# A change to a kernel

A Trainium2 kernel in raw Bass. Each change is traced through the code before it is run; then its result is given, and at the end why.

## The inputs

From the reference program:

~~~python
D_MODEL = 1024
BATCH = 1
SEQ = 1024
DEPTH = 1
DEC_BATCH = 8
DEC_SEQ = 1
PAST_LEN = 4096
PAGE_SIZE = 128
D_CONV = 512
CONV_W = 3
N_HEADS = 8
Q_LORA = 384
KV_LORA = 256
NOPE_DIM = 64
ROPE_DIM = 32
V_DIM = 64
QK_DIM = NOPE_DIM + ROPE_DIM
ROPE_BASE = 10000.0
ATTN_SCALE = QK_DIM ** -0.5
Q_BLOCK = 128
N_GROUPS = 4
EXP_PER_GROUP = 8
N_EXPERTS = N_GROUPS * EXP_PER_GROUP
TOP_K = 2
D_EXPERT = 512
MOE_BLOCK = 128
DN_ALPHA = (2 * DEPTH) ** 0.25
DN_BETA = (8 * DEPTH) ** -0.25
LN_EPS = 1e-5
RMS_EPS = 1e-6
_IN_SPLITS = (D_CONV, 2 * D_CONV, 3 * D_CONV, 3 * D_CONV + Q_LORA,
              3 * D_CONV + Q_LORA + KV_LORA, 3 * D_CONV + Q_LORA + KV_LORA + ROPE_DIM,
              3 * D_CONV + Q_LORA + KV_LORA + ROPE_DIM + D_MODEL)
IN_COLS = 3 * D_CONV + Q_LORA + KV_LORA + ROPE_DIM + 2 * D_MODEL
kernel_name = 'hybrid_conv_mla_hmoe_step'
~~~

The reference program's inputs, by name, type and shape:

~~~text
x_prompt: float32 [1, 1024, 1024]
x_sample: float32 [8, 1, 1024]
cache_ckv: float32 [1, 320, 128, 256]
cache_krope: float32 [1, 320, 128, 32]
state_conv: float32 [1, 8, 2, 512]
page_table: int32 [8, 32]
w_in: float32 [1, 1024, 4256]
conv_w: float32 [1, 3, 512]
q_norm_g: float32 [1, 384]
w_uq: float32 [1, 384, 768]
kv_norm_g: float32 [1, 256]
w_uk: float32 [1, 256, 8, 64]
w_uv: float32 [1, 256, 8, 64]
w_br_conv: float32 [1, 512, 1024]
w_br_attn: float32 [1, 512, 1024]
w_o: float32 [1, 1024, 1024]
ln1_g: float32 [1, 1024]
ln1_b: float32 [1, 1024]
router_w_group: float32 [1, 1024, 4]
router_b_group: float32 [1, 4]
router_w_expert: float32 [1, 1024, 32]
router_b_expert: float32 [1, 32]
w_gate: float32 [1, 32, 1024, 512]
w_up: float32 [1, 32, 1024, 512]
w_down: float32 [1, 32, 512, 1024]
ln2_g: float32 [1, 1024]
ln2_b: float32 [1, 1024]
~~~

## The kernel

This version passes the check below. Parts that the changes do not touch are left out, as marked.

~~~python
from contextlib import ExitStack
import numpy as np
import concourse.bass as bass
from concourse import mybir
F32 = mybir.dt.float32
I32 = mybir.dt.int32
U32 = mybir.dt.uint32
ALU = mybir.AluOpType
ACT = mybir.ActivationFunctionType
AX_X = mybir.AxisListType.X
ds = bass.ds
P = 128
D = 1024
SEQ = 1024
NS = 8
T = SEQ + NS
NT = SEQ // P + 1
KD = D // P
DC = 512
NH = 8
QL_ = 384
CL = 256
NOPE, ROPE, VD = 64, 32, 64
# ... lines 24 to 28 left out
NLD = NPG // RT
# ... lines 30 to 32 left out
NE = NG * EG
FE = 512
ALPHA = 2.0 ** 0.25
LN_EPS, RMS_EPS = 1e-5, 1e-6
NOVER = (2 * T - 1) // P
NBLK = NE + NOVER
# ... lines 39 to 50 left out
        self.eng, self.sem, self.base, self.n = eng, sem, 0, 0
    def link(self, ins):
        self.n += 1
        ins.then_inc(self.sem, 1)
        self.eng.wait_ge(self.sem, self.base + self.n)
# ... lines 56 to 61 left out
def build(nc, a):
    ctx = ExitStack()
    with ctx:
        def sem(name):
            return ctx.enter_context(nc.semaphore(name))
        arena = ctx.enter_context(nc.sbuf_tensor("arena", [P, 53200], F32))
        psum = ctx.enter_context(nc.psum_tensor("psum", [P, 8, 512], F32))
        ctx.enter_context(nc.allow_non_contiguous_dma(reason="small vectors laid out over partitions"))
        def at(off, *shape):
            n = int(np.prod(shape))
            v = arena[:, off:off + n]
            if len(shape) == 2:
                v = v.rearrange("p (a b) -> p a b", b=shape[1])
            if len(shape) == 3:
                v = v.rearrange("p (a b c) -> p a b c", b=shape[1], c=shape[2])
            return v
        class Zone:
            def __init__(self, lo, hi):
                self.o, self.hi = lo, hi
            def __call__(self, *shape):
                v = at(self.o, *shape)
                self.o += int(np.prod(shape))
                assert self.o <= self.hi, (self.o, self.hi)
                return v
        Z0, Z1, Z2, Z3, Z4, END = 0, 9216, 17472, 25664, 50240, 53200
# ... lines 87 to 155 left out
        mT = at(Z1, KD, T)
        wo_sb = at(Z2, KD, D)
        z = Zone(HALF_W, Z4)
        xr = z(3, D)
        ln_t = z(2, D)
        ln1g, ln1b = z(D), z(D)
        hT = z(2, KD, P)
# ... lines 163 to 170 stand in the diff
        act_t = z(FE)
        hid = z(2, FE)
# ... lines 173 to 182 stand in the diff
        fin = h_sb
        ln2g, ln2b = at(oh_at, D), at(oh_at + D, D)
        z = Zone(Z4, END)
        ident = z(P)
# ... lines 187 to 226 left out
        wts, p_sum = z(2, NT), z(NT)
        d_f, slot_of = z(2, NT), z(2, NT)
        tok_i, tok_f = z(NT), z(NT)
# ... lines 230 to 235 stand in the diff
        x_ld = [sem(f"x_ld{i}") for i in range(3)]
        xt_done = sem("xt_done")
        xt_act, xt_dve = sem("xt_act"), sem("xt_dve")
# ... lines 239 to 255 left out
        wgate_ld = [sem(f"wgate_ld{i}") for i in range(4)]
# ... lines 257 to 285 left out
        ln1_ld = sem("ln1_ld")
        wo_done, r_dve, var_dve, sd_act = sem("wo_done"), sem("r_dve"), sem("var_dve"), sem("sd_act")
        h_dve, h_out = sem("h_dve"), sem("h_out")
# ... lines 289 to 295 stand in the diff
        th_done, th_act, d_done, y_act, y_dve = sem("th_done"), sem("th_act"), sem("d_done"), sem("y_act"), sem("y_dve")
        rows_out, sums_whole = sem("rows_out"), sem("sums_whole")
        xg_clear = sem("xg_clear")
        ow_ld, ox_ld, ov_out = sem("ow_ld"), sem("ox_ld"), sem("ov_out")
        wt_rdy, ws_done, ws_dve = sem("wt_rdy"), sem("ws_done"), sem("ws_dve")
# ... lines 301 to 304 left out
        ah_act, ah_out = sem("ah_act"), [sem("ah_out0"), sem("ah_out1")]
        gates = nc.dram_tensor("gates", (KD, 2, P, T), F32).ap()
        h_rows = nc.dram_tensor("h_rows", (T, D), F32).ap()
        rec_rows = nc.dram_tensor("rec_rows", (NH * (SEQ // P), P), F32).ap()
        sums = nc.dram_tensor("sums", (T + P, D), F32).ap()
        block = ctx.enter_context(nc.Block())
        NQ = SEQ // P
        FB = 2
        def fill_ps(rows=P, lo=0):
# ... lines 314 to 323 left out
            return 3 * hh + b + (6 + 18 * (p - 1) + 11 if p else 0)
        def fills_before(i, k):
            return (PRE if i or k >= 0 else 0) + sum(map(sum, PAIR_FILLS[:i])) + sum(PAIR_FILLS[i][:max(k, 0)])
# ... lines 327 to 332 stand in the diff
        def slot_of_fill(m):
            n = m - PRE_FILLS
            if n < 0:
                return (-1, 0)
            b, n = divmod(n, sum(FILLS))
# ... lines 338 to 348 left out
        def bset(s, rows=P, lo=0):
            return psum[lo:lo + rows, 3 * s:3 * s + 3, 0:SP3]
        @block.sync
        def _(sp):
# ... lines 353 to 382 left out
            def load_gate(p, s):
                col = (C_GC, C_GA)[s % 2] + (2 * p + s // 2) * P
                sp.dma_start(wring[:, s, :, :], w_in[:, :, col:col + P]).then_inc(wgate_ld[s], 16)
# ... lines 386 to 423 left out
            for hh in range(2):
                one = rec_rows.rearrange("(c h i) q -> h c (i q)", h=2, i=NQ)[hh]
                sp.dma_start(rec_all[VD * hh:VD * (hh + 1)], one.partition_broadcast(VD)).then_inc(rec_ld, 16)
# ... lines 427 to 432 left out
            def load_branch(j, par):
                for g, w in enumerate((w_bc, w_ba)):
                    sp.dma_start(wring[:, 2 * par + g, 0:4, :], w[:, :, ds(j * P, P)]).then_inc(wgate_ld[2 * par + g], 16)
                    sp.dma_start(gate_in[:, 2 * par + g, :], gates[ds(j, 1), g, :, :].rearrange("a p n -> (a p) n")).then_inc(gate_ld[2 * par + g], 16)
# ... lines 437 to 459 left out
            sp.dma_start(ln1b, a["ln1_b"][0].partition_broadcast(P)).then_inc(ln1_ld, 16)
            sp.dma_start(w_r[:, :, 0:NG], rw("router_w_group")).then_inc(ln1_ld, 16)
# ... lines 462 to 476 stand in the diff
                if t + 3 < NT:
                    load_residual(t + 3)
            sp.wait_ge(lg_done, NT)
# ... lines 480 to 490 stand in the diff
                with sp.Fori(0, NOVER) as o:
                    on = sp.value_load(ov_on[0:1, ds(o, 1)].bitcast(I32), min_val=0, max_val=1)
# ... lines 493 to 500 stand in the diff
                r = rows_of(t)
                sp.dma_start(fin[0:r, t, :], sums[t * P:t * P + r, :]).then_inc(f_ld[t], 16)
# ... lines 503 to 506 left out
            sp.wait_ge(h_out, 16 * NT)
# ... lines 508 to 516 left out
        def _(pool):
            pool.memset(ident, 0.0).then_inc(pool_const, 1)
# ... lines 519 to 539 left out
            pool.dma_start(pt_i.bitcast(I32), a["page_table"].rearrange("b (g q) -> q (b g)", q=RT)).then_inc(idx_i, 16)
            pool.memset(sel, 1.0).then_inc(pool_sel, 1)
            pool.iota(row_i.bitcast(I32), pattern=[[0, 1]], base=0, channel_multiplier=1).then_inc(pool_sel, 1)
            pool.wait_ge(pool_sel, 1)
            RW = P // RT
            pool.affine_select(out=sel, in_=sel, compare_op=ALU.is_ge, fill=0.0, base=0, pattern=[[1, P]], channel_multiplier=-RW).then_inc(pool_sel, 1)
            pool.wait_ge(pool_sel, 3)
            pool.affine_select(out=sel, in_=sel, compare_op=ALU.is_ge, fill=0.0, base=RW - 1, pattern=[[-1, P]], channel_multiplier=RW).then_inc(pool_sel, 1)
# ... lines 548 to 550 left out
            def load_cache(b):
                for g in range(NLD):
                    off = bass.IndirectOffsetOnAxis(ap=cache_idx[:, b * NLD + g:b * NLD + g + 1].bitcast(U32), axis=0)
                    pool.indirect_dma_start(kn[b % 2][:, g, :, :].rearrange("p r c -> p (r c)"), None, ckv_rows, off).then_inc(kn_ld[b % 2][g], 16)
                    pool.indirect_dma_start(kr_in[b % 2][:, g, :], None, kr_rows, off).then_inc(kn_ld[b % 2][g], 16)
# ... lines 556 to 569 left out
            pool.wait_ge(m_dve, KD)
            for v, c in ((m1, 0.0), (m2, 0.0), (m12, 0.0), (cum[:, 0, :], 0.0), (gx, 0.0), (lg, -3e38)):
# ... lines 572 to 601 stand in the diff
                for o in range(NOVER):
                    with pool.If(pool.value_load(ov_on[0:1, o:o + 1].bitcast(I32), min_val=0, max_val=1)):
                        if o > 0:
                            pool.wait_ge(te_done, NE + o)
                        gather_block(NE + o, 0, ox_ld)
                        pool.wait_ge(y_act, NE + o + 1)
                        add_rows(NE + o, 0, ov_out)
# ... lines 609 to 611 left out
            for t in range(NT):
                v = fin[0:rows_of(t), t, :]
                pool.wait_ge(g_dve, t + 1)
                pool.tensor_tensor(v, v, ln2b[0:rows_of(t)], ALU.add).then_inc(f_pool, 1)
        @block.tensor
        def _(pe):
            mm = nc.tensor.matmul
# ... lines 619 to 644 left out
            for n in range(NPRE):
# ... lines 646 to 658 left out
                if n == SUM_KV + 2:
                    pe.wait_ge(pool_sel, 4)
                    pe.wait_ge(idx_f, 1)
                    mm(psum[:, 7, 0:NS * NLD], sel, pt_f, start=True, stop=True).then_inc(idx_done, 1)
# ... lines 663 to 920 left out
            with pe.Fori(0, KD // 2) as i:
                for par in range(2):
                    j = 2 * i + par
                    for g, (src, free) in enumerate(((convT, yc_dve), (oT, ya_dve))):
                        pe.wait_ge(wgate_ld[2 * par + g], 16 * (NH // 2) + 16 * i + 16)
# ... lines 926 to 961 left out
            mm(psum[:, 0, 0:NT * NE], tri, every(m12), start=True, stop=False)
            mm(psum[:, 0, 0:NT * NE], ones, every(cum[:, 0:NT, :]), start=False, stop=True)
            mm(psum[:, 1, 0:NE], ones, cum[:, NT, :], start=True, stop=True).then_inc(pos_done, 1)
            for n in range(2 * NT):
                r = rows_of(n % NT)
# ... lines 967 to 988 stand in the diff
                for n in range(2 * NT):
# ... lines 990 to 1031 stand in the diff
                with pe.Fori(0, NOVER) as o:
                    on = pe.value_load(ov_on[0:1, ds(o, 1)].bitcast(I32), min_val=0, max_val=1)
                    with pe.If(on):
                        pe.wait_ge(ox_ld, 16 * o + 16)
                        pe.wait_ge(y_act, NE + o)
# ... lines 1037 to 1048 stand in the diff
                r = rows_of(t)
                act.wait_ge(xt_done, 2 * t + 1)
                nc.scalar.copy(xT[:, 0:4, t * P:t * P + r],
                               psum[:, 2 * (t % 2), :].rearrange("p (k n) -> p k n", n=P)[:, :, 0:r]).then_inc(xt_act, 1)
            for k, dsts in enumerate((((0, ckvT[:, 0, :]), (1, ckvT[:, 1, :])), ((4, cqT[:, 0, :]), (5, cqT[:, 1, :]), (6, cqT[:, 2, :])))):
                for n, dst in dsts:
                    act.wait_ge(proj_done, n + 1)
                    nc.scalar.copy(third(dst), bset(n % 2)).then_inc(setev[n % 2], 1)
                act.wait_ge(setev[1], (SUM_KV, SUM_Q)[k] // 2 + 1)
                nc.scalar.activation(rs[:, k, :], rs[:, k, :], ACT.Sqrt).then_inc(std_ready, 1)
            for t in range(NT):
                r = rows_of(t)
                if t < NQ:
                    act.wait_ge(v_done, t + 1)
                    nc.scalar.copy(v_sb[:, t, :, :], psum[:, t % 2, :].rearrange("p (h d) -> p h d", d=VD)).then_inc(v_act, 1)
# ... lines 1064 to 1066 left out
                nc.scalar.copy(nat[0:r, t % 2, :], psum[0:r, 6 + t % 2, 0:CL + ROPE]).then_inc(nat_ev, 1)
            def gates_left(p, lo, hi):
                for j in range(3 * 4):
                    if lo <= KD * j + KD - 1 < hi:
# ... lines 1071 to 1075 left out
                        nc.scalar.copy(gate_st[s % 2][:, b * SP3:(b + 1) * SP3], psum[:, GB + n % 3, 0:SP3]).then_inc(chunk_act, 1)
            def q_left(p, hh, b):
# ... lines 1078 to 1081 left out
                nc.scalar.copy(qT[:, hh, b * SP3:(b + 1) * SP3], psum[:, GB + n % 3, 0:SP3]).then_inc(chunk_act, 1)
            def k_left(p):
                act.wait_ge(k_done, p + 1)
                nc.scalar.copy(kT[0:NOPE, 0, :], scores_ps(0)[0:NOPE]).then_inc(k_act, 1)
# ... lines 1086 to 1092 left out
            def turned_left(p, i, hh):
                act.wait_ge(pt_done, 2 * (NQ * p + i) + hh + 1)
                w = min((i + 1) * P, 512)
                nc.scalar.copy(probT[:, hh, 0:w // P, :].rearrange("p k n -> p (k n)"), psum[:, 2 * hh, 0:w]).then_inc(pt_act, 1)
# ... lines 1097 to 1141 left out
            def rope_turned(b, half):
                act.wait_ge(krt_done, 2 * b + half + 1)
                nc.scalar.copy(krt_s[:, half, :], psum[:, 5, :]).then_inc(krt_act, 1)
# ... lines 1145 to 1148 left out
            def probs_left(b):
                act.wait_ge(spt_done, b + 1)
                nc.scalar.copy(s_probT[:, 0:4, :, :].rearrange("p g q h -> p (g q h)"), psum[:, 6, :]).then_inc(spt_left, 1)
# ... lines 1152 to 1180 left out
            nc.scalar.activation(c_w[0:NS], c_dif[0:NS], ACT.Exp, scale=SCALE).then_inc(small_left, 1)
            act.wait_ge(ue_done, 1)
            nc.scalar.copy(uend_nat[0:10, :], psum[0:10, 1, :]).then_inc(ue_ev, 1)
            with act.Fori(0, KD // 2) as i:
                for par in range(2):
                    for g in range(2):
                        act.wait_ge(gate_ld[2 * par + g], GATE_BASE[2 * par + g] + 16 * i + 16)
                        nc.scalar.activation(gate_in[:, 2 * par + g, :], gate_in[:, 2 * par + g, :], ACT.Sigmoid).then_inc(sg_act, 1)
            for t in range(NT):
# ... lines 1190 to 1195 left out
                for n in range(2):
                    ins = nc.scalar.copy(hT[:, t % 2, 4 * n:4 * n + 4, 0:r], psum[:, 4 + n, :].rearrange("p (k n) -> p k n", n=P)[:, :, 0:r])
                ins.then_inc(ht_act, 1)
                if t >= 2:
                    act.wait_ge(ah_out[t % 2], 16 * (t // 2))
                nc.scalar.mul(ah[0:r, t % 2, :], h_sb[0:r, t, :], ALPHA).then_inc(ah_act, 1)
                act.wait_ge(ah_act, t + 1)
# ... lines 1203 to 1245 stand in the diff
                    on = act.value_load(ov_on[0:1, ds(o, 1)].bitcast(I32), min_val=0, max_val=1)
                    with act.If(on):
                        act.wait_ge(te_done, NE + o + 1)
                        rows_turned(0, (0, 1)).then_inc(te_act, 1)
                        act.wait_ge(g_done, NE + o + 1)
                        gate_sig().then_inc(gs_act, 1)
                        act.wait_ge(th_done, NE + o + 1)
                        hidden_turned(0).then_inc(th_act, 1)
                        act.wait_ge(d_done, NE + o + 1)
                        act.wait_ge(ov_out, 16 * o)
                        weighted(NE + o, 0, 0)
                        weighted(NE + o, 0, 1).then_inc(y_act, 1)
            for t in range(NT):
# ... lines 1259 to 1263 left out
                nc.scalar.activation(v, v, ACT.Identity, bias=rsm[0:r, t % 2, 3:4], scale=rsm[0:r, t % 2, 2:3]).then_inc(n_act, 1)
        @block.vector
        def _(dve):
            chain = Chain(dve, dve_chain)
            link = chain.link
            tt, stt = nc.vector.tensor_tensor, nc.vector.scalar_tensor_tensor
# ... lines 1270 to 1284 left out
            for k, (xs, g, n, width, at_step) in enumerate(((ckvT, kvg, 2, CL, SUM_KV), (cqT, qg, 3, QL_, SUM_Q))):
                if k == 1:
# ... lines 1287 to 1293 left out
                    nc.vector.tensor_copy(pt_f, pt_i.bitcast(I32)).then_inc(idx_f, 1)
                    for c in range(3):
                        if c == 2:
                            dve.wait_ge(idx_done, 1)
                            nc.vector.tensor_scalar(cache_idx.bitcast(I32), psum[:, 7, 0:NS * NLD], float(P // RT), row_f, ALU.mult, ALU.add).then_inc(idx_ready, 1)
# ... lines 1299 to 1301 left out
                nc.vector.tensor_scalar(third(rs[:, k, :]), bset(1), 1.0 / width, RMS_EPS, ALU.mult, ALU.add).then_inc(setev[1], 1)
# ... lines 1303 to 1475 left out
            with dve.Fori(0, KD // 2) as i:
                chain.enter(i, 0)
                for par in range(2):
# ... lines 1479 to 1487 left out
                    tt(mT[:, ds(j, 1), :].rearrange("p a n -> p (a n)"), gate_in[:, 2 * par, :], gate_in[:, 2 * par + 1, :], ALU.add).then_inc(m_dve, 1)
# ... lines 1489 to 1494 left out
            ts = nc.vector.tensor_scalar
# ... lines 1496 to 1500 left out
            def norm1(t):
# ... lines 1502 to 1505 left out
                stt(out=v, in0=xr[0:r, t % 3, :], scalar=ALPHA, in1=psum[0:r, 2 * s:2 * s + 2, :].rearrange("p b n -> p (b n)"), op0=ALU.mult, op1=ALU.add).then_inc(r_dve, 1)
# ... lines 1507 to 1512 left out
                tt(h_sb[0:r, t, :], v, ln1b[0:r], ALU.add).then_inc(h_dve, 1)
            def choose(t):
# ... lines 1515 to 1518 left out
                tt(le[0:r], let, r_bias[0:r, NG:NG + NE], ALU.add).then_inc(lg_dve, 1)
# ... lines 1520 to 1532 left out
                link(tt(m12[0:r, t, :], m1[0:r, t, :], m2[0:r, t, :], ALU.add))
                tt(cum[:, t + 1, :], cum[:, t, :], m12[:, t, :], ALU.add).then_inc(sel_dve, 1)
# ... lines 1535 to 1537 left out
            for t in range(1, NT):
                norm1(t)
# ... lines 1540 to 1549 stand in the diff
                link(nc.vector.tensor_copy(ob[:, 1 - cur, 0:step], ob[:, cur, 0:step]))
                link(tt(ob[:, 1 - cur, step:NE], ob[:, cur, step:NE], ob[:, cur, 0:NE - step], ALU.add))
# ... lines 1552 to 1563 stand in the diff
                link(nc.vector.tensor_reduce(d_f[:, k, :], r_t, AX_X, ALU.add))
            link(nc.vector.tensor_copy(slot_of.bitcast(I32), d_f))
            link(ts(row_i2.bitcast(I32), slot_of.bitcast(I32), P - 1, None, ALU.bitwise_and))
            link(ts(blk_i.bitcast(I32), slot_of.bitcast(I32), 7, None, ALU.logical_shift_right))
            link(nc.vector.tensor_copy(row_f2, row_i2.bitcast(I32)))
            link(nc.vector.tensor_copy(blk_f, blk_i.bitcast(I32)))
            wide = lambda v, c: v.rearrange("p k (t o) -> p (k t) o", o=1).broadcast_to([P, 2 * NT, c])
# ... lines 1571 to 1574 left out
            for n in range(0, 2 * NT, OH):
                tt(oh_row[:, n:n + OH, :], iota_f.rearrange("p (o c) -> p o c", o=1).broadcast_to([P, OH, P]),
                   wide(row_f2, P)[:, n:n + OH, :], ALU.is_equal).then_inc(oh_dve, 1)
            over_o = lambda v: v.rearrange("p (o e) -> p o e", o=1).broadcast_to([P, NOVER, NE])
            link(tt(o_cmp, over_o(total), iota_f[:, 0:NOVER].rearrange("p (o e) -> p o e", e=1).broadcast_to([P, NOVER, NE]), ALU.is_le))
            link(nc.vector.tensor_reduce(ov_f, o_cmp, AX_X, ALU.add))
# ... lines 1581 to 1586 stand in the diff
            dve.wait_ge(gx_act, 1)
            e2 = gx[:, :, NG:NG + 1].rearrange("p t o -> p (t o)")
            link(nc.vector.tensor_reduce(p_sum, gx[:, :, 0:NG], AX_X, ALU.add))
            link(ts(wts[:, 0, :], e2, 1.0, None, ALU.add))
            link(tt(wts[:, 0, :], wts[:, 0, :], p_sum, ALU.mult))
# ... lines 1592 to 1633 stand in the diff
                    on = dve.value_load(ov_on[0:1, ds(o, 1)].bitcast(I32), min_val=0, max_val=1)
                    with dve.If(on):
                        dve.wait_ge(gs_act, NE + o + 1)
                        tt(act_t, sig, psum[:, 2, :], ALU.mult).then_inc(gm_dve, 1)
                        dve.wait_ge(gm_dve, NE + o + 1)
                        dve.wait_ge(u_done, NE + o + 1)
                        tt(hid[:, 0, :], act_t, psum[:, 3, :], ALU.mult).then_inc(hu_dve, 1)
# ... lines 1641 to 1645 left out
            def factors(t):
# ... lines 1647 to 1649 left out
                stt(out=rsm[0:r, s, 3:4], in0=mv[0:r, s, 0:1], scalar=-1.0, in1=rsm[0:r, s, 2:3], op0=ALU.mult, op1=ALU.mult).then_inc(nb_dve, 1)
# ... lines 1651 to 1669 left out
def rope_tables():
    pos = np.concatenate([np.arange(SEQ), np.full(NS, PAST)]).astype(np.float32)
    half = ROPE // 2
# ... lines 1673 to 1690 left out
~~~

## The check

Each version is built for the chip and then run in the instruction-level simulator with its race detector on. The run must end, and the outputs must be finite and agree with the reference within bounds. A version can fail by a data race, a semaphore race, a deadlock, NaN or inf, wrong values, a read of memory that it has not written, or a refusal by the build. The simulator fills memory that was never written with NaN and refuses most reads of bytes that still belong to an earlier tile. The race detector takes semaphore waits and drains, with what follows from them, as order. Queue order serves between TensorE's matmuls and transposes, except in the row-tile case below; on another engine it does not order a compute instruction's write after an earlier compute instruction's read, whatever the distance. It also counts as data races, when nothing orders them, two engines on one PSUM bank and 32-partition quadrant, reads included; two matmuls from different row tiles of one tiling mode into one bank and quadrant; and two Pool instructions in which different Q7 cores both read or both write the same 16 partitions, the cores being counted from each operand's start partition. A wait on an engine's compute instruction covers its earlier compute instructions. Most reads of SBUF or PSUM bytes last written under another tensor's name are refused, padding included.

## Change 1, to the kernel above

~~~diff
--- before.py
+++ after.py
@@ -163,8 +163,9 @@
         w_r = z(KD, NG + NE)
         ah = z(2, D)
         z = Zone(Z3, Z4)
-        we = [(z(KD, FE), z(KD, FE), z(4, D)) for _ in range(2)]
-        z = Zone(Z1, Z3)
+        MAT = KD * FE
+        ring_at = [Z3 + i * MAT for i in range(6)] + [Z0, Z0 + MAT, Z3 - 64 - 2 * MAT, Z3 - 64 - MAT]
+        z = Zone(Z0 + 2 * MAT, Z3)
         xg = z(2, D)
         xgT = z(2, KD, P)
         sig = z(FE)
@@ -173,10 +174,13 @@
         hhT = z(2, 4, P)
         yo = z(2, D)
         oh_at = z.o
+        assert oh_at == ring_at[8]
         oh_row = z(2 * NT, P)
         oh_blk, oh_w = z(2 * NT, NBLK), z(2 * NT, NBLK)
         r_pos, r_d, r_t = z(NT, NE), z(NT, NE), z(NT, NE)
         extra, skip, ob = z(NE), z(NE), z(2, NE)
+        count, key, rank, cap = z(NE), z(NE), z(NE), z(NE)
+        r_cmp = z(NE, NE)
         o_cmp = z(NOVER, NE)
         row_i2, blk_i = z(2, NT), z(2, NT)
         row_f2, blk_f = z(2, NT), z(2, NT)
@@ -230,6 +234,7 @@
         iota_i, iota_f = z(P), z(P)
         blk_tok, w_slot = z(NBLK), z(NBLK)
         pad_row, blk_pad = z(1), z(NBLK)
+        order = z(NE)
         ov_f, ov_e, ov_on = z(NOVER), z(NOVER), z(NOVER)
         consts_in = sem("consts_in")
         pool_const = sem("pool_const")
@@ -289,7 +294,9 @@
         ht_done, ht_act, lg_done, lg_dve = sem("ht_done"), sem("ht_act"), sem("lg_done"), sem("lg_dve")
         pool_rt, sel_dve, gx_act = sem("pool_rt"), sem("sel_dve"), sem("gx_act")
         pos_done, oh_dve, tb_done, blk_dve = sem("pos_done"), sem("oh_dve"), sem("tb_done"), sem("blk_dve")
-        we_ld = [[sem(f"we_ld{p}{m}") for m in range(3)] for p in range(2)]
+        we_ld = [sem(f"we_ld{i}") for i in range(6)] + wgate_ld
+        WE_BASE = [0] * 6 + [16 * (NH // 2 + KD // 2)] * 4
+        ord_dve = sem("ord_dve")
         xg_ld = [sem("xg_ld0"), sem("xg_ld1")]
         te_done, te_act, te_dve = sem("te_done"), sem("te_act"), sem("te_dve")
         g_done, u_done, gs_act, gm_dve, hu_dve = sem("g_done"), sem("u_done"), sem("gs_act"), sem("gm_dve"), sem("hu_dve")
@@ -327,6 +334,21 @@
         def right_halves(n):
             p, rest = divmod(n + 1, 2 * NQ)
             return NQ * p + max(0, rest - NQ)
+        FIXED, FULL = 2, 20
+        RANK = list(range(FIXED))
+        for f, l in zip(range(FIXED, FULL, 3), range(FULL, NE, 2)):
+            RANK += [f, f + 1, l, f + 2, l + 1]
+        assert sorted(RANK) == list(range(NE))
+        RING = len(ring_at)
+        def full(n):
+            return RANK[n] < FULL
+        def room(n):
+            return P if full(n) else P // 2
+        def ring(j):
+            v = at(ring_at[j % RING], MAT)
+            return v.rearrange("p (k n) -> p k n", n=D if j % 3 == 2 else FE)
+        def landed(j):
+            return WE_BASE[j % RING] + 16 * (j // RING + 1)
         w_in = a["w_in"][0].rearrange("(k p) n -> p k n", p=P)
         FILLS = (5, 4, 3, 1, 4, 2, 4, 2, 6)
         PRE_FILLS, N_FILLS = 24, 12 * 3 * KD
@@ -462,15 +484,15 @@
             sp.dma_start(w_r[:, :, NG:NG + NE], rw("router_w_expert")).then_inc(ln1_ld, 16)
             sp.dma_start(r_bias[:, 0:NG], a["router_b_group"][0].partition_broadcast(P)).then_inc(ln1_ld, 16)
             sp.dma_start(r_bias[:, NG:NG + NE], a["router_b_expert"][0].partition_broadcast(P)).then_inc(ln1_ld, 16)
-            def weights(e):
-                one = lambda n: a[n][0, ds(e, 1)].rearrange("o (p k) n -> p (o k) n", p=P)
-                return one("w_gate"), one("w_up"), one("w_down")
-            def load_expert(e, par, used=True):
-                for m, w in enumerate(weights(e)):
-                    if used:
-                        sp.wait_ge((g_done, u_done, d_done)[m], e - 1)
-                    sp.dma_start(we[par][m], w).then_inc(we_ld[par][m], 16)
-            load_expert(0, 0, used=False)
+            def matrix(m, e):
+                return a[("w_gate", "w_up", "w_down")[m]][0, ds(e, 1)].rearrange("o (p k) n -> p (o k) n", p=P)
+            def load_matrix(j, e):
+                if j >= RING:
+                    n, m = divmod(j - RING, 3)
+                    sp.wait_ge((g_done, u_done, d_done)[m], n + 1)
+                sp.dma_start(ring(j), matrix(j % 3, e)).then_inc(we_ld[j % RING], 16)
+            for m in range(3):
+                load_matrix(m, 0)
             for t in range(NT):
                 sp.wait_ge(h_dve, t + 1)
                 sp.dma_start(h_rows[t * P:t * P + rows_of(t), :], h_sb[0:rows_of(t), t, :]).then_inc(h_out, 16)
@@ -480,11 +502,17 @@
             sp.wait_ge(h_dve, NT)
             for q in range(2):
                 sp.wait_ge(ah_out[q], 16 * ((NT - q + 1) // 2))
-            load_expert(1, 1, used=False)
-            with sp.Fori(0, NE // 2 - 1) as i:
-                for par in range(2):
-                    load_expert(2 * i + 2 + par, par)
-            sp.wait_ge(ws_dve, 1)
+            for m in range(3):
+                load_matrix(3 + m, 1)
+            sp.wait_ge(h_out, 16 * NT)
+            sp.wait_ge(ord_dve, 1)
+            for n in range(2, NE):
+                e = sp.value_load(order[0:1, RANK[n]:RANK[n] + 1].bitcast(I32), min_val=0, max_val=NE - 1)
+                for m in range(3):
+                    if 3 * n + m == 8:
+                        sp.wait_ge(ws_dve, 1)
+                    load_matrix(3 * n + m, e)
+            sp.wait_ge(d_done, NE - 2)
             sp.dma_start(ln2g, a["ln2_g"][0].partition_broadcast(P)).then_inc(ln1_ld, 16)
             sp.dma_start(ln2b, a["ln2_b"][0].partition_broadcast(P)).then_inc(ln1_ld, 16)
             with sp.If(sp.value_load(ov_on[0:1, 0:1].bitcast(I32), min_val=0, max_val=1)):
@@ -493,8 +521,8 @@
                     with sp.If(on):
                         e = sp.value_load(ov_e[0:1, ds(o, 1)].bitcast(I32), min_val=0, max_val=NE - 1)
                         sp.wait_ge(d_done, NE + o)
-                        for m, w in enumerate(weights(e)):
-                            sp.dma_start(we[0][m], w).then_inc(ow_ld, 16)
+                        for m in range(3):
+                            sp.dma_start(ring(m), matrix(m, e)).then_inc(ow_ld, 16)
             sp.wait_ge(sums_whole, 1)
             sp.wait_ge(h_out, 16 * NT)
             for t in range(NT):
@@ -572,30 +600,30 @@
                 pool.memset(v, c).then_inc(pool_rt, 1)
             pool.iota(iota_i.bitcast(I32), pattern=[[1, P]], base=0, channel_multiplier=0).then_inc(pool_rt, 1)
             pool.iota(tok_i.bitcast(I32), pattern=[[P, NT]], base=1, channel_multiplier=1).then_inc(pool_rt, 1)
-            def gather_block(blk, par, loaded):
-                off = bass.IndirectOffsetOnAxis(ap=blk_tok[:, blk:blk + 1].bitcast(U32), axis=0)
-                pool.indirect_dma_start(xg[:, par, :], None, h_rows, off, bounds_check=T - 1, oob_is_err=False).then_inc(loaded, 16)
-            def add_rows(blk, par, out):
-                off = bass.IndirectOffsetOnAxis(ap=blk_tok[:, blk:blk + 1].bitcast(U32), axis=0)
-                pool.indirect_dma_start(sums, off, yo[:, par, :], None, compute_op=ALU.add).then_inc(out, 16)
+            def gather_block(blk, par, loaded, rows=P):
+                off = bass.IndirectOffsetOnAxis(ap=blk_tok[0:rows, blk:blk + 1].bitcast(U32), axis=0)
+                pool.indirect_dma_start(xg[0:rows, par, :], None, h_rows, off, bounds_check=T - 1, oob_is_err=False).then_inc(loaded, 16)
+            def add_rows(blk, par, out, rows=P):
+                off = bass.IndirectOffsetOnAxis(ap=blk_tok[0:rows, blk:blk + 1].bitcast(U32), axis=0)
+                pool.indirect_dma_start(sums, off, yo[0:rows, par, :], None, compute_op=ALU.add).then_inc(out, 16)
             pool.wait_ge(pos_done, 1)
+            pool.wait_ge(h_out, 16 * NT)
             pool.memset(xg, 0.0).then_inc(xg_clear, 1)
             pool.wait_ge(xg_clear, 1)
             pool.wait_ge(blk_dve, 1)
-            pool.wait_ge(h_out, 16 * NT)
             for q in range(2):
                 pool.wait_ge(ah_out[q], 16 * ((NT - q + 1) // 2))
             for e in range(NE + 4):
                 if e < NE:
                     if e >= 2:
                         pool.wait_ge(te_done, e - 1)
-                    gather_block(e, e % 2, xg_ld[e % 2])
+                    gather_block(RANK[e], e % 2, xg_ld[e % 2], room(e))
                 if e >= 4:
                     pool.wait_ge(y_act, e - 3)
                     pool.wait_ge(y_dve, e - 3)
                     if e >= 5:
                         pool.wait_ge(rows_out, 16 * (e - 4))
-                    add_rows(e - 4, e % 2, rows_out)
+                    add_rows(RANK[e - 4], e % 2, rows_out, room(e - 4))
             pool.wait_ge(te_done, NE)
             pool.wait_ge(rows_out, 16 * NE)
             with pool.If(pool.value_load(ov_on[0:1, 0:1].bitcast(I32), min_val=0, max_val=1)):
@@ -967,22 +995,32 @@
                 pe.wait_ge(oh_dve, n // OH + 1)
                 ins = mm(psum[:, 2, 0:NBLK], oh_row[0:r, n, :], oh_blk[0:r, n, :], start=(n == 0), stop=(n == 2 * NT - 1))
             ins.then_inc(tb_done, 1)
-            def turn_block(par):
+            def turn_block(par, rows=P):
                 for k in range(KD):
-                    ins = nc.tensor.transpose(psum[:, k // 4, (k % 4) * P:(k % 4 + 1) * P], xg[:, par, k:D:KD], ident)
+                    ins = nc.tensor.transpose(psum[:, k // 4, (k % 4) * P:(k % 4) * P + rows], xg[0:rows, par, k:D:KD], ident[0:rows, 0:rows])
                 return ins
             def up(bank, w, xpar):
                 for k in range(KD):
                     ins = mm(psum[:, bank, :], xgT[:, xpar, k, :], w[:, k, :], start=(k == 0), stop=(k == KD - 1))
                 return ins
-            def turn_hidden(par):
+            def up_halves(wg, wu, xpar):
+                for k in range(KD):
+                    g = mm(psum[0:64, 2, :], xgT[:, xpar, k, 0:64], wg[:, k, :], start=(k == 0), stop=(k == KD - 1))
+                    u = mm(psum[64:P, 3, :], xgT[:, xpar, k, 0:64], wu[:, k, :], start=(k == 0), stop=(k == KD - 1))
+                return g, u
+            def turn_hidden(par, rows=P):
                 for k in range(4):
-                    ins = nc.tensor.transpose(psum[:, 4, k * P:(k + 1) * P], hid[:, par, k:FE:4], ident)
+                    ins = nc.tensor.transpose(psum[:, 4, k * P:k * P + rows], hid[0:rows, par, k:FE:4], ident[0:rows, 0:rows])
                 return ins
             def down(w, par):
                 for k in range(4):
                     for n in range(2):
                         ins = mm(psum[:, 5 + n, :], hhT[:, par, k, :], w[:, k, n * 512:(n + 1) * 512], start=(k == 0), stop=(k == 3))
+                return ins
+            def down_halves(w, par):
+                for k in range(4):
+                    for n in range(2):
+                        ins = mm(psum[64 * n:64 * n + 64, 5 + n, :], hhT[:, par, k, 0:64], w[:, k, n * 512:(n + 1) * 512], start=(k == 0), stop=(k == 3))
                 return ins
             def slot_weights():
                 pe.wait_ge(wt_rdy, 1)
@@ -990,42 +1028,45 @@
                     r = rows_of(n % NT)
                     ins = mm(psum[:, 7, 0:NBLK], oh_row[0:r, n, :], oh_w[0:r, n, :], start=(n == 0), stop=(n == 2 * NT - 1))
                 ins.then_inc(ws_done, 1)
-            def expert(e, half, par, first=False, last=False):
-                pe.wait_ge(we_ld[par][0], 16 * half + 16)
-                pe.wait_ge(te_act, e + 1)
-                pe.wait_ge(te_dve, e + 1)
-                pe.wait_ge(gm_dve, e)
-                up(2, we[par][0], par).then_inc(g_done, 1)
-                pe.wait_ge(we_ld[par][1], 16 * half + 16)
-                pe.wait_ge(hu_dve, e)
-                up(3, we[par][1], par).then_inc(u_done, 1)
-                if not last:
-                    pe.wait_ge(xg_ld[1 - par], 16 * (half + par) + 16)
-                    turn_block(1 - par).then_inc(te_done, 1)
-                if not first:
-                    pe.wait_ge(we_ld[1 - par][2], 16 * (half + par - 1) + 16)
-                    pe.wait_ge(th_act, e)
-                    pe.wait_ge(y_act, e - 1)
-                    pe.wait_ge(y_dve, e - 1)
-                    down(we[1 - par][2], 1 - par).then_inc(d_done, 1)
+            def gate_up(n):
+                pe.wait_ge(we_ld[3 * n % RING], landed(3 * n))
+                pe.wait_ge(te_act, n + 1)
+                pe.wait_ge(te_dve, n + 1)
+                pe.wait_ge(gm_dve, n)
+                if full(n):
+                    up(2, ring(3 * n), n % 2).then_inc(g_done, 1)
+                    pe.wait_ge(we_ld[(3 * n + 1) % RING], landed(3 * n + 1))
+                    pe.wait_ge(hu_dve, n)
+                    up(3, ring(3 * n + 1), n % 2).then_inc(u_done, 1)
+                else:
+                    pe.wait_ge(we_ld[(3 * n + 1) % RING], landed(3 * n + 1))
+                    pe.wait_ge(hu_dve, n)
+                    g, u = up_halves(ring(3 * n), ring(3 * n + 1), n % 2)
+                    g.then_inc(g_done, 1)
+                    u.then_inc(u_done, 1)
+            def rows_in(n):
+                pe.wait_ge(xg_ld[n % 2], 16 * (n // 2 + 1))
+                turn_block(n % 2, room(n)).then_inc(te_done, 1)
+            def down_proj(n):
+                pe.wait_ge(we_ld[(3 * n + 2) % RING], landed(3 * n + 2))
+                pe.wait_ge(th_act, n + 1)
+                pe.wait_ge(y_act, n)
+                pe.wait_ge(y_dve, n)
+                (down if full(n) else down_halves)(ring(3 * n + 2), n % 2).then_inc(d_done, 1)
+            pe.wait_ge(blk_dve, 1)
+            rows_in(0)
+            for n in range(NE):
+                gate_up(n)
+                if n + 1 < NE:
+                    rows_in(n + 1)
+                if n:
+                    down_proj(n - 1)
                 else:
                     slot_weights()
-                pe.wait_ge(hu_dve, e + 1)
-                pe.wait_ge(th_act, e)
-                turn_hidden(par).then_inc(th_done, 1)
-            pe.wait_ge(blk_dve, 1)
-            pe.wait_ge(xg_ld[0], 16)
-            turn_block(0).then_inc(te_done, 1)
-            expert(0, 0, 0, first=True)
-            with pe.Fori(0, NE // 2 - 1) as i:
-                expert(2 * i + 1, i, 1)
-                expert(2 * i + 2, i + 1, 0)
-            expert(NE - 1, NE // 2 - 1, 1, last=True)
-            pe.wait_ge(we_ld[1][2], 16 * (NE // 2))
-            pe.wait_ge(th_act, NE)
-            pe.wait_ge(y_act, NE - 1)
-            pe.wait_ge(y_dve, NE - 1)
-            down(we[1][2], 1).then_inc(d_done, 1)
+                pe.wait_ge(hu_dve, n + 1)
+                pe.wait_ge(th_act, n)
+                turn_hidden(n % 2, room(n)).then_inc(th_done, 1)
+            down_proj(NE - 1)
             pe.wait_ge(y_act, NE)
             pe.wait_ge(y_dve, NE)
             with pe.If(pe.value_load(ov_on[0:1, 0:1].bitcast(I32), min_val=0, max_val=1)):
@@ -1037,12 +1078,12 @@
                         turn_block(0).then_inc(te_done, 1)
                         pe.wait_ge(te_act, NE + o + 1)
                         pe.wait_ge(ow_ld, 48 * o + 48)
-                        up(2, we[0][0], 0).then_inc(g_done, 1)
-                        up(3, we[0][1], 0).then_inc(u_done, 1)
+                        up(2, ring(0), 0).then_inc(g_done, 1)
+                        up(3, ring(1), 0).then_inc(u_done, 1)
                         pe.wait_ge(hu_dve, NE + o + 1)
                         turn_hidden(0).then_inc(th_done, 1)
                         pe.wait_ge(th_act, NE + o + 1)
-                        down(we[0][2], 0).then_inc(d_done, 1)
+                        down(ring(2), 0).then_inc(d_done, 1)
         @block.scalar
         def _(act):
             for t in range(NT):
@@ -1203,43 +1244,39 @@
                 act.dma_start(sums[t * P:t * P + r, :], ah[0:r, t % 2, :]).then_inc(ah_out[t % 2], 16)
             act.wait_ge(sel_dve, NT)
             nc.scalar.activation(gx, gx, ACT.Exp).then_inc(gx_act, 1)
-            def rows_turned(par, banks):
+            def rows_turned(par, banks, rows=P):
                 for n in banks:
-                    ins = nc.scalar.copy(xgT[:, par, 4 * n:4 * n + 4, :].rearrange("p k n -> p (k n)"), psum[:, n, :])
+                    ins = nc.scalar.copy(xgT[:, par, 4 * n:4 * n + 4, 0:rows], psum[:, n, :].rearrange("p (k n) -> p k n", n=P)[:, :, 0:rows])
                 return ins
-            def gate_sig():
-                return nc.scalar.activation(sig, psum[:, 2, :], ACT.Sigmoid)
-            def hidden_turned(par):
-                return nc.scalar.copy(hhT[:, par, :, :].rearrange("p k n -> p (k n)"), psum[:, 4, :])
+            def gate_sig(rows=P):
+                return nc.scalar.activation(sig[0:rows], psum[0:rows, 2, :], ACT.Sigmoid)
+            def hidden_turned(par, rows=P):
+                return nc.scalar.copy(hhT[:, par, :, 0:rows], psum[:, 4, :].rearrange("p (k n) -> p k n", n=P)[:, :, 0:rows])
             def weighted(blk, par, n):
                 return nc.scalar.activation(yo[:, par, n * 512:(n + 1) * 512], psum[:, 5 + n, :], ACT.Copy, scale=w_slot[:, ds(blk, 1)])
-            def down_out(e, par, reuse=True):
-                act.wait_ge(d_done, e + 1)
-                if reuse:
-                    act.wait_ge(rows_out, 16 * (e - 1))
-                weighted(e, par, 0).then_inc(y_act, 1)
-            def act_expert(e, par, first=False, last=False, reuse=True):
-                act.wait_ge(g_done, e + 1)
-                act.wait_ge(gm_dve, e)
-                gate_sig().then_inc(gs_act, 1)
-                if not last:
-                    act.wait_ge(te_done, e + 2)
-                    rows_turned(1 - par, (0,)).then_inc(te_act, 1)
-                if not first:
-                    down_out(e - 1, 1 - par, reuse)
-                act.wait_ge(th_done, e + 1)
-                hidden_turned(par).then_inc(th_act, 1)
-            act.wait_ge(te_done, 1)
-            rows_turned(0, (0,)).then_inc(te_act, 1)
-            act_expert(0, 0, first=True)
-            act.wait_ge(ws_dve, 1)
-            act_expert(1, 1, reuse=False)
-            act_expert(2, 0, reuse=False)
-            with act.Fori(1, NE // 2 - 1) as i:
-                act_expert(2 * i + 1, 1)
-                act_expert(2 * i + 2, 0)
-            act_expert(NE - 1, 1, last=True)
-            down_out(NE - 1, 1)
+            def down_out(n):
+                act.wait_ge(d_done, n + 1)
+                if n >= 2:
+                    act.wait_ge(rows_out, 16 * (n - 1))
+                r, c = room(n), RANK[n]
+                nc.scalar.activation(yo[0:r, n % 2, 0:512], psum[0:r, 5, :], ACT.Copy, scale=w_slot[0:r, c:c + 1]).then_inc(y_act, 1)
+            def rows_left(n):
+                act.wait_ge(te_done, n + 1)
+                rows_turned(n % 2, (0,), room(n)).then_inc(te_act, 1)
+            rows_left(0)
+            for n in range(NE):
+                act.wait_ge(g_done, n + 1)
+                act.wait_ge(gm_dve, n)
+                gate_sig(room(n)).then_inc(gs_act, 1)
+                if n + 1 < NE:
+                    rows_left(n + 1)
+                if n == 1:
+                    act.wait_ge(ws_dve, 2)
+                if n:
+                    down_out(n - 1)
+                act.wait_ge(th_done, n + 1)
+                hidden_turned(n % 2, room(n)).then_inc(th_act, 1)
+            down_out(NE - 1)
             act.wait_ge(rows_out, 16 * NE)
             with act.If(act.value_load(ov_on[0:1, 0:1].bitcast(I32), min_val=0, max_val=1)):
                 with act.Fori(0, NOVER) as o:
@@ -1540,10 +1577,20 @@
                 choose(t - 1)
             choose(NT - 1)
             dve.wait_ge(pos_done, 1)
+            to_e = lambda v: v.rearrange("p (o e) -> p o e", o=1).broadcast_to([P, NE, NE])
+            of_e = lambda v: v.rearrange("p (e o) -> p e o", o=1).broadcast_to([P, NE, NE])
+            link(stt(out=key, in0=psum[:, 1, 0:NE], scalar=float(NE), in1=iota_f[:, 0:NE], op0=ALU.mult, op1=ALU.subtract))
+            for e in range(FIXED):
+                link(nc.vector.memset(key[:, e:e + 1], float(4 * T * NE - e)))
+            link(tt(r_cmp, to_e(key), of_e(key), ALU.is_gt))
+            link(nc.vector.tensor_reduce(rank, r_cmp, AX_X, ALU.add))
+            link(ts(cap, rank, float(FULL), float(P // 2), ALU.is_lt, ALU.mult))
+            link(ts(cap, cap, float(P // 2), None, ALU.add))
+            link(tt(count, psum[:, 1, 0:NE], cap, ALU.subtract))
             link(nc.vector.tensor_copy(r_pos.rearrange("p t e -> p (t e)"), psum[:, 0, 0:NT * NE]))
             link(nc.vector.memset(extra, 0.0))
-            for j in range(1, -(-T // P)):
-                link(stt(out=extra, in0=psum[:, 1, 0:NE], scalar=float(P * j), in1=extra, op0=ALU.is_gt, op1=ALU.add))
+            for j in range(-(-T // P)):
+                link(stt(out=extra, in0=count, scalar=float(P * j), in1=extra, op0=ALU.is_gt, op1=ALU.add))
             link(nc.vector.tensor_copy(ob[:, 0, :], extra))
             step, cur = 1, 0
             while step < NE:
@@ -1552,12 +1599,13 @@
                 step, cur = 2 * step, 1 - cur
             total = ob[:, cur, :]
             link(tt(skip, total, extra, ALU.subtract))
-            link(tt(skip, skip, iota_f[:, 0:NE], ALU.subtract))
-            link(ts(skip, skip, float(NE - 1), float(P), ALU.add, ALU.mult))
+            link(tt(skip, skip, rank, ALU.subtract))
+            link(ts(skip, skip, float(NE), float(P), ALU.add, ALU.mult))
+            link(tt(skip, skip, cap, ALU.subtract))
             over_t = lambda v: v.rearrange("p (o e) -> p o e", o=1).broadcast_to([P, NT, NE])
-            link(ts(r_t, r_pos, float(P), None, ALU.is_ge))
+            link(tt(r_t, r_pos, over_t(cap), ALU.is_ge))
             link(tt(r_t, r_t, over_t(skip), ALU.mult))
-            link(stt(out=r_d, in0=over_t(iota_f[:, 0:NE]), scalar=float(P), in1=r_pos, op0=ALU.mult, op1=ALU.add))
+            link(stt(out=r_d, in0=over_t(rank), scalar=float(P), in1=r_pos, op0=ALU.mult, op1=ALU.add))
             link(tt(r_d, r_d, r_t, ALU.add))
             for k, m in enumerate((m1, m2)):
                 link(tt(r_t, r_d, m, ALU.mult))
@@ -1581,6 +1629,10 @@
             link(ts(ov_e.bitcast(I32), ov_f, float(NE - 1), None, ALU.min))
             link(ts(ov_on.bitcast(I32), iota_f[:, 0:NOVER], total[:, NE - 1:NE], None, ALU.is_lt))
             link(ts(pad_row, tok_f[:, 0:1], float(T), None, ALU.add))
+            link(tt(r_cmp, to_e(rank), of_e(iota_f[:, 0:NE]), ALU.is_equal))
+            link(tt(r_cmp, r_cmp, to_e(iota_f[:, 0:NE]), ALU.mult))
+            link(nc.vector.tensor_reduce(key, r_cmp, AX_X, ALU.add))
+            nc.vector.tensor_copy(order.bitcast(I32), key).then_inc(ord_dve, 1)
             dve.wait_ge(tb_done, 1)
             link(ts(blk_pad, psum[:, 2, 0:NBLK], 0.0, pad_row, ALU.is_equal, ALU.mult))
             stt(out=blk_tok.bitcast(I32), in0=psum[:, 2, 0:NBLK], scalar=-1.0, in1=blk_pad, op0=ALU.add, op1=ALU.add).then_inc(blk_dve, 1)
@@ -1592,42 +1644,46 @@
             link(nc.vector.reciprocal(wts[:, 0, :], wts[:, 0, :]))
             link(tt(wts[:, 1, :], wts[:, 0, :], e2, ALU.mult))
             tt(oh_w, oh_w, wide(wts, NBLK), ALU.mult).then_inc(wt_rdy, 1)
-            def swiglu(e, par):
-                dve.wait_ge(gs_act, e + 1)
-                tt(act_t, sig, psum[:, 2, :], ALU.mult).then_inc(gm_dve, 1)
-                dve.wait_ge(gm_dve, e + 1)
-                dve.wait_ge(u_done, e + 1)
-                tt(hid[:, par, :], act_t, psum[:, 3, :], ALU.mult).then_inc(hu_dve, 1)
-            def rows_right(e, par):
-                dve.wait_ge(te_done, e + 1)
-                nc.vector.tensor_copy(xgT[:, par, 4:8, :].rearrange("p k n -> p (k n)"), psum[:, 1, :]).then_inc(te_dve, 1)
-            def down_right(e, par, reuse=True):
-                dve.wait_ge(d_done, e + 1)
-                if reuse:
-                    dve.wait_ge(rows_out, 16 * (e - 1))
-                ts(yo[:, par, 512:D], psum[:, 6, :], w_slot[:, ds(e, 1)], None, ALU.mult).then_inc(y_dve, 1)
-            def dve_expert(e, par, reuse=True):
-                dve.wait_ge(th_done, e - 1)
-                swiglu(e, par)
-                rows_right(e + 1, 1 - par)
-                down_right(e - 1, 1 - par, reuse)
-            rows_right(0, 0)
-            swiglu(0, 0)
-            rows_right(1, 1)
-            dve.wait_ge(ws_done, 1)
-            nc.vector.tensor_copy(w_slot, psum[:, 7, 0:NBLK]).then_inc(ws_dve, 1)
-            dve.wait_ge(ws_dve, 1)
-            swiglu(1, 1)
-            rows_right(2, 0)
-            down_right(0, 0, reuse=False)
-            dve_expert(2, 0, reuse=False)
-            with dve.Fori(1, NE // 2 - 1) as i:
-                for par in (1, 0):
-                    dve_expert(2 * i + 1 if par else 2 * i + 2, par)
-            dve.wait_ge(th_done, NE - 2)
-            swiglu(NE - 1, 1)
-            down_right(NE - 2, 0)
-            down_right(NE - 1, 1)
+            def swiglu(n):
+                dve.wait_ge(gs_act, n + 1)
+                if full(n):
+                    tt(act_t, sig, psum[:, 2, :], ALU.mult).then_inc(gm_dve, 1)
+                else:
+                    tt(act_t[64:P], sig[0:64], psum[0:64, 2, :], ALU.mult).then_inc(gm_dve, 1)
+                dve.wait_ge(gm_dve, n + 1)
+                dve.wait_ge(u_done, n + 1)
+                if full(n):
+                    tt(hid[:, n % 2, :], act_t, psum[:, 3, :], ALU.mult).then_inc(hu_dve, 1)
+                else:
+                    tt(hid[0:64, n % 2, :], act_t[64:P], psum[64:P, 3, :], ALU.mult).then_inc(hu_dve, 1)
+            def rows_right(n):
+                dve.wait_ge(te_done, n + 1)
+                r = room(n)
+                nc.vector.tensor_copy(xgT[:, n % 2, 4:8, 0:r], psum[:, 1, :].rearrange("p (k n) -> p k n", n=P)[:, :, 0:r]).then_inc(te_dve, 1)
+            def down_right(n):
+                dve.wait_ge(d_done, n + 1)
+                if n >= 2:
+                    dve.wait_ge(rows_out, 16 * (n - 1))
+                c, r = RANK[n], room(n)
+                lo = P - r
+                ts(yo[0:r, n % 2, 512:D], psum[lo:lo + r, 6, :], w_slot[lo:lo + r, c:c + 1], None, ALU.mult).then_inc(y_dve, 1)
+            rows_right(0)
+            for n in range(NE):
+                if n >= 2:
+                    dve.wait_ge(th_done, n - 1)
+                swiglu(n)
+                if n + 1 < NE:
+                    rows_right(n + 1)
+                if n == 0:
+                    dve.wait_ge(ws_done, 1)
+                    nc.vector.tensor_copy(w_slot, psum[:, 7, 0:NBLK]).then_inc(ws_dve, 1)
+                    dve.wait_ge(ws_dve, 1)
+                    nc.vector.tensor_copy(w_slot[64:P, FULL:NE], w_slot[0:64, FULL:NE]).then_inc(ws_dve, 1)
+                if n == 1:
+                    dve.wait_ge(ws_dve, 2)
+                if n:
+                    down_right(n - 1)
+            down_right(NE - 1)
             dve.wait_ge(th_done, NE)
             with dve.If(dve.value_load(ov_on[0:1, 0:1].bitcast(I32), min_val=0, max_val=1)):
                 with dve.Fori(0, NOVER) as o:
~~~

### Trace

1. Hunks in order.
- 163: `we` becomes a ten-slot ring, `MAT` = 4096 words; the expert zone moves to `Z0 + 2 * MAT`.
- 173: assert on `oh_at`; new `count`, `key`, `rank`, `cap`, `r_cmp`.
- 230: `order` in the Z4 zone.
- 289: `we_ld` gains the four `wgate_ld`; `WE_BASE`, `ord_dve`.
- 327: `RANK`, `room`, `ring`, `landed`.
- 462, 480, 493: SP loads by ring slot, experts from `order`; ln2 loads wait on `d_done`.
- 572: Pool gathers and scatters `room` rows; the `h_out` wait precedes the memset.
- 967 to 1037: PE half forms in banks 2, 3, 5, 6; unrolled loop.
- 1203: ACT half forms; `ws_dve` 2.
- 1540 to 1581: DVE ranks, capacities, `order`.
- 1592: DVE half forms, `w_slot` copy to partitions 64 to 127.

2. Layout. Does the assert hold? Start 8192; `xg` 2048, `xgT` 2048, `sig` 512, `act_t` 512, `hid` 1024, `hhT` 1024, `yo` 2048 give 17408 = 25664 − 64 − 8192. It holds. From `oh_at`, with NBLK = 32 + 16 = 48: 2304 + 1728 + 864 + 128 + 128 + 1024 + 512 + 72 = 6760 words against 8256 available; lines after 182's window are not printed. `order` adds 32 words to a zone whose total cannot be formed. Slot 6 is 0 to 4096, slot 7 to 8192, slot 8 is 17408 to 21504, slot 9 to 25600.

3. `RANK` = 0, 1, then 2, 3, 20, 4, 21, up to 17, 18, 30, 19, 31: six groups of five, sorted equal to 0 to 31. Half blocks fall at n = 4, 6, 9, 11, up to 29, 31.

4. Ring counts. j = 6 to 9 use `wgate_ld[0..3]`; base 16·(4 + 4) = 128 agrees with the passing wait `16 * (NH // 2) + 16 * i + 16`, which reaches 128 at i = 3. `landed(6)` = 144, `landed(10)` = 32, `landed(95)` = 160. Reuse: j = 10 waits `g_done` ≥ 1, the reader of j = 0; j = 12 waits `d_done` ≥ 1, reader of j = 2; j = 95 has j − 10 = 85 = 3·28 + 1 and waits `u_done` ≥ 29. Each reload follows a reader that waited for the previous count, so no semaphore has two loads in flight. A cycle? Load j waits on readers of j − 10 (load 8 on `ws_dve` ≥ 1 instead), and of the loads these need only earlier ones. None forms.

5. Slots 6, 7 and `xg` in Z0. `fin = h_sb` and the wait `h_out ≥ 16 * NT` point to `h_sb` living there; its allocation is left out. SP waits `h_out`, `ah_out` and `lg_done` first, and Pool now waits `h_out` before `memset(xg)`. ACT's `mul` of `h_sb` at t = 8: SP's `ah_out` waits cover it. For Pool, the memset precedes its `ah_out` waits, so the path runs through `pos_done`. `xg` is 8192 to 10240; with `h_sb` [9, 1024] at Z0, tile 8 is 8192 to 9216, read by `nc.scalar.mul(ah..., h_sb[0:r, t, :], ALPHA).then_inc(ah_act, 1)`, issued after the copy that increments `ht_act`. Is that read ordered before the memset? `pos_done` follows `sel_dve`, `lg_done`, `ht_act` = 9, and `ht_act` comes from the instruction before the `mul`, so it does not cover it. `h_out` is incremented by SP's DMAs, which wait on `h_dve` alone. `gx_act` comes after the `mul`, but DVE waits on it only after `blk_dve`, and Pool has not waited on either at the memset. No printed line orders ACT's read of tile 8 against Pool's write, provided `h_sb` starts at Z0.

6. How firm is that placement? Z1 − Z0 = 9216 = NT·D exactly. `mT` holds Z1, `wo_sb` holds Z2, and the passing code placed the expert buffers in Z1 to Z3 and weights in Z3 to Z4, leaving Z0 as the only large zone for `h_sb`, which must survive as `fin` destination beside `ln2g` at `oh_at`. The place of `pool.wait_ge(h_out, 16 * NT)` ahead of the memset serves only a reader of `h_sb`. The first use of the `ah_out` waits on Pool stands after `blk_dve`, too late. Lines 556 to 569 precede `m_dve` and cannot cover the later `mul`. The `lg_done` producer on PE is left out; the printed `ah_act` use is ACT's own wait. The conflict: ACT reads words 8192 to 9216 on partitions 0 to 7, Pool writes 8192 to 10240 on all partitions, with no wait between. This is a data race.

7. Slots 8 and 9. j = 8 waits `ws_dve` ≥ 1, which follows `ws_done`, the last PE read of `oh_row` and `oh_w`. DVE's routing scratch in slot 9 (from 21504: `r_d`, `r_cmp`, `key`) is read by instructions earlier than the `ws_dve` increment, so the wait covers them. `ws_dve` now reaches 2; DVE waits for 1 before its second increment, while SP's wait for 1 is not ordered with the second increment, though either value implies the first copy on the same engine.

8. ln2 loads into 17408 to 19456, slot 8. Last user j = 88 = 3·29 + 1, read by up of n = 29; `d_done` ≥ 30 is down of n = 29, later on PE. Closed. `fin` over slots 6, 7 follows `sums_whole`.

9. Half PSUM forms. `up_halves` writes bank 2 partitions 0 to 63 and bank 3 partitions 64 to 127, separate banks, same row tile, each with its own start. ACT reads bank 2 before `gs_act`, DVE after it. `down_halves` gives bank 5 to ACT and bank 6 to DVE. DVE operands: `sig[0:64]` with PSUM 0:64, `act_t[64:P]` with PSUM 64:128, one SBUF input each; the pointer scalar `w_slot[64:128]` matches its PSUM input and is written by the second copy, waited at `ws_dve` ≥ 2. That copy overwrites partitions 64 to 127 after the wait for 1. Its ranges do not overlap.

10. Stale reads. Half blocks read only columns 0:64 of `xgT`, `hhT` and the transposed banks, all just written; full blocks rewrite everything. `yo[0:64]` is all that is scattered.

11. Routing values. `key` = 32·count − e is distinct per expert; experts 0 and 1 get 4·1032·32 − e, above 1032·32, so ranks 0 and 1 match SP's fixed loads. `cap` is 128 below rank 20, else 64. For position ≥ `cap`: slot = rank·128 + pos + (before − rank + 32)·128 − cap = (32 + before)·128 + pos − cap, the overflow blocks. `order[r]` inverts `rank`, written before `ord_dve`. Can overflow exceed NOVER = 16 blocks? The smallest twelve experts average near or below 64 tokens, so a few blocks at most are expected; it depends on data.

12. Weighing. Layout, ring counts, PSUM use and routing close on printed lines. The unordered pair of steps 5 and 6, ACT's last read of `h_sb` against Pool's `memset(xg, 0.0)`, is unordered on every schedule if `h_sb` sits at Z0, which the sizes and the new waits indicate. It is met before the expert loop, ahead of the doubtful `ws_dve` wait. The forecast is a data race.

Verdict before the run: it fails with a data race (chance of passing: 17 in 100).

### Result

The version failed with a data race.

~~~text
RaceCondition: Single-core race (core 0)
WRITE(arena) without proper synchronization with prior op READ(arena) which is Activation instruction #400, but this WRITE is only synchronized with Activation instructions through #399.
Prior Instruction I-8838 : ACT Activation wait:S[ah_out0]>=64 out=[dt.float32@arena_set+47456:[[53200, 8], [1, 1024]]] in=[dt.float32@arena_set+8192:[[53200, 8], [1, 1024]], 0, 1.189207115002721, 0] func=ActivationFunctionType.Identity  update:S[ah_act]++1
Current Instruction I-1271 :  PL Memset wait:S[h_out]>=144 out=[dt.float32@arena_set+8192:[[53200, 128], [1, 2048]]] mode=Const constant=0  update:S[xg_clear]++1
~~~

## Trying a fix

Step 5 found it. Activation #400 is tile 8's `mul`, reading 8192 on 8 partitions after `ah_out0` ≥ 64; I-1271 is `memset(xg, 0.0)`, ordered only through #399 and `h_out` ≥ 144. The existing `ah_out` waits must precede the memset.

~~~diff
--- before.py
+++ after.py
@@ -609,9 +609,9 @@
             pool.wait_ge(pos_done, 1)
             pool.wait_ge(h_out, 16 * NT)
+            for q in range(2):
+                pool.wait_ge(ah_out[q], 16 * ((NT - q + 1) // 2))
             pool.memset(xg, 0.0).then_inc(xg_clear, 1)
             pool.wait_ge(xg_clear, 1)
             pool.wait_ge(blk_dve, 1)
-            for q in range(2):
-                pool.wait_ge(ah_out[q], 16 * ((NT - q + 1) // 2))
             for e in range(NE + 4):
                 if e < NE:
~~~

`ah_out[0]` reaches 80 only after the DMA that ACT issues behind `ah_act` ≥ 9, so the `mul` precedes the memset. Those DMAs need nothing that Pool does later, so no cycle forms, and the waits still precede the scatters. SP's loads into slots 6 and 7 already wait for `ah_out`. The half-block PSUM forms, the ring counts and the overflow bound may hide a second fault, but the printed lines give them order. Chance of passing: 83 in 100.

The patched version passed the check.

The run confirms that Pool's `ah_out` waits now order tile 8's `mul` before the memset; the patched version was not run on a chip. The patch cures the fault. Its waits are only moved, and the scatters keep them. It gives up the memset's overlap with ACT's last `ah` stores, which is more order than the read alone needs: a Pool wait for `ah_act` ≥ 9 would do, so the word "must" in the try is too strong. The half forms and the ring passed together with it; none was tested alone.

## Why change 1 failed

A compute instruction's write must be synchronized with every earlier read of the same bytes by another engine, as the message says for this pair; a wait on a compute instruction covers that one, its engine's earlier compute ones and what these waited for, but no later one on its engine. Before the change, addresses kept this pair apart: `xg` began at Z1 = 9216, where `h_sb` ends.

A chip is exposed too: the Trainium skill, "Trainium Architecture — The Big Picture", calls unsynchronized access to the same memory a real hazard. A memset that landed before the read would zero tile 8's rows of `ah` and with them the starting value of the `sums` rows of the 8 decode tokens (not run).

The trace in hindsight. Steps 5 and 6 decided it. They rested on the left-out allocation of `h_sb`, inferred from Z1 − Z0 = 9216; the message bears the placement out. The path from `ht_act` to `pos_done` also ran through left-out lines and agrees with "through #399". One remark in step 2 is false: the lines after 182 are printed (`fin = h_sb`, the `ln2g` line, then `z = Zone(Z4, END)`), so the sum of 6760 words against 8256 was already complete. It did not affect the verdict.

Step 7's doubt over SP's wait for `ws_dve` ≥ 1 is settled: DVE waits for the first increment before the copy that makes the second, so the increment that the wait did not count is ordered after the one it counted, which is safe. The patched version keeps those lines. The Z4 zone's total, left open in step 2, was settled when the failing version built past the assert in `Zone`. Step 11 left the overflow against NOVER = 16 to the data, but it can be counted for any inputs: with two choices per token the counts sum to 2·1032 = 2064. If no expert of rank 20 or above overflows, there are at most 2063 // 128 = 16 blocks. If one does, the 18 experts of ranks 2 to 19 hold at least 65 each, 1170 together, and each overflow block takes at least 64 of the 894 left, so there are at most 13.

To carry over. When a change moves a buffer onto arena words that an earlier tensor held, list every engine's last read and last write of those words, not only those of the DMAs. Check that each new writer is ordered after that access, itself or through work that it waited for: by a wait on a semaphore incremented by that instruction or by work that itself waited for that access, or, if the access is a compute instruction's, by a drain of its engine or a wait on a semaphore incremented by a later compute instruction on its engine.
